# A change to a kernel

A Trainium2 kernel in raw Bass. Each change is traced through the code before it is run; then its result is given, and at the end why.

## The inputs

From the reference program:

~~~python
D_MODEL = 1024
BATCH = 1
SEQ = 1024
DEPTH = 2
DEC_BATCH = 8
DEC_SEQ = 4
PAST_LEN = 2048
PAGE_SIZE = 128
HEAD_DIM = 64
SSD_HEADS = 8
SSD_INNER = SSD_HEADS * HEAD_DIM
SSD_GROUPS = 2
SSD_STATE = 64
SSD_CONV_W = 4
SSD_CONV_DIM = SSD_INNER + 2 * SSD_GROUPS * SSD_STATE
SSD_CHUNK = 128
ATT_HEADS = 4
ATT_WIDTH = ATT_HEADS * HEAD_DIM
IDX_HEADS = 4
IDX_DIM = 64
TOPK_MAX = 256
Q_BLOCK = 128
ROPE_THETA = 10000.0
CC_GROUPS = 4
CC_WIDTH = CC_GROUPS * HEAD_DIM
CC_CONV_W = 31
MIX_WIDTH = SSD_INNER + ATT_WIDTH + CC_WIDTH
D_FF = 2816
FFN_CONV_W = 3
ALPHA = (2 * DEPTH) ** 0.25
BETA = (8 * DEPTH) ** -0.25
EPS = 1e-5
IN_SIZES = (SSD_INNER, SSD_CONV_DIM, SSD_HEADS,
            ATT_WIDTH, ATT_WIDTH, ATT_WIDTH,
            IDX_HEADS * IDX_DIM, IDX_DIM, IDX_HEADS,
            2 * CC_WIDTH)
D_IN = sum(IN_SIZES)
kernel_name = 'hybrid_ssd_dsa_conformer_decoder_step'
~~~

The reference program's inputs, by name, type and shape:

~~~text
x_prompt: float32 [1, 1024, 1024]
x_sample: float32 [8, 4, 1024]
cache_k: float32 [160, 2, 128, 4, 64]
cache_v: float32 [160, 2, 128, 4, 64]
cache_kidx: float32 [160, 2, 128, 64]
page_table: int32 [8, 16]
state_ssm: float32 [8, 2, 8, 64, 64]
state_ssd_conv: float32 [8, 2, 3, 768]
state_cc_conv: float32 [8, 2, 30, 256]
state_ffn_conv: float32 [8, 2, 2, 5632]
ln0_g: float32 [1024]
ln0_b: float32 [1024]
w_in: float32 [2, 1024, 2892]
ssd_conv_w: float32 [2, 4, 768]
ssd_conv_b: float32 [2, 768]
ssd_dt_bias: float32 [2, 8]
ssd_a_log: float32 [2, 8]
ssd_d: float32 [2, 8]
ssd_norm_g: float32 [2, 512]
cc_conv_w: float32 [2, 31, 256]
cc_conv_b: float32 [2, 256]
cc_ln_g: float32 [2, 256]
cc_ln_b: float32 [2, 256]
w_out: float32 [2, 1024, 1024]
ln1_g: float32 [2, 1024]
ln1_b: float32 [2, 1024]
ffn_w_up: float32 [2, 1024, 5632]
ffn_conv_w: float32 [2, 3, 5632]
ffn_conv_b: float32 [2, 5632]
ffn_w_down: float32 [2, 2816, 1024]
ln2_g: float32 [2, 1024]
ln2_b: float32 [2, 1024]
~~~

## The kernel

This version passes the check below. Parts that the changes do not touch are left out, as marked.

~~~python
from contextlib import ExitStack
import numpy as np
import concourse.bass as bass
from concourse import mybir
F32 = mybir.dt.float32
I32 = mybir.dt.int32
BF16 = mybir.dt.bfloat16
F16 = mybir.dt.float16
F32R = mybir.dt.float32r
ALU = mybir.AluOpType
ACT = mybir.ActivationFunctionType
AX = mybir.AxisListType
D_MODEL, SEQ, DEPTH, DEC_BATCH, DEC_SEQ, PAST_LEN, PAGE = 1024, 1024, 2, 8, 4, 2048, 128
# ... lines 14 to 16 left out
ATT_HEADS, IDX_HEADS, TOPK = 4, 4, 256
CC_WIDTH, CC_W, D_FF, FFN_W = 256, 31, 2816, 3
ALPHA, EPS = (2 * DEPTH) ** 0.25, 1e-5
P = 128
NS = DEC_BATCH * DEC_SEQ
TOK = SEQ + NS
KT = D_MODEL // P
PAGES = PAST_LEN // PAGE
NCHUNK = SEQ // P
# ... lines 26 to 32 left out
QUARTERS = 4
# ... lines 34 to 36 left out
T_KI, T_QI, T_XBC, T_GATE, T_GLU, T_Z, T_K, T_Q, T_V = 0, 1, 3, 9, 11, 13, 17, 19, 21
N_IN = 23
DT_ROW, WI_ROW = 64, 96
# ... lines 40 to 46 left out
V_RMSG, V_D = _cols(4), _cols(4)
# ... lines 48 to 53 left out
for _n, _w in (("ident", P), ("causal", P), ("causalT", P), ("tri", P), ("rot", P), ("dup", P), ("rotdup", P), ("swap", P),
               ("causalT_s", NS), ("tri_s", NS), ("block_s", NS), ("newmask", NS), ("rep", P), ("quarter", P), ("qsel", 4), ("below", 7), ("surplus", 7), ("repT", NS),
               ("hsel", IDX_HEADS), ("bsel", DEC_BATCH), ("cos", TOK), ("sin", TOK)):
    CONSTS[_n] = (_c, _w)
    _c += _w
NCONST = _c
def seg(width):
    h = width - 1
# ... lines 62 to 71 left out
IN_ORDER = [T_GATE, T_GLU, T_GATE + 1, T_GLU + 1] + list(range(T_XBC, T_GATE)) + list(range(T_Z, N_IN))
# ... lines 73 to 90 left out
JOB = {name: n for n, name in enumerate(JOBS)}
# ... lines 92 to 99 left out
LOADS += [(_k, _g) for _k in ("key", "value") for _g in range(STREAM)]
# ... lines 101 to 103 left out
for _n, _name in enumerate(LOADS):
    SLOTS[_name] = _n % NSLOT
    _sum[_n % NSLOT] += {"kidx": 256, "key": 64, "value": 64}.get(_name[0], 16)
    ARRIVED[_name] = _sum[_n % NSLOT]
SPLIT = [n for n in JOBS if n[0] in ("out", "up", "down")]
NORM_TILES = {"cc": 2}
BLOCKS = [(i, h) for i in range(NCHUNK) for h in range(ATT_HEADS)]
TURNED_AT, WEIGHED_AT = 4, 7
def turns_of_pair(p):
# ... lines 113 to 118 stand in the diff
def values_of_pair(p):
    return range(max(3 * (p - WEIGHED_AT), 0), min(max(3 * (p - WEIGHED_AT) + 3, 0), STREAM))
SCORED = [(i, t, k, min(512, (i + 1) * P - k)) for i in range(2, NCHUNK) for t in range(2) for k in range(0, (i + 1) * P, 512)]
SCANNED = (3, 4, 5, 6, 7)
SCAN_SCALE = 2.0 ** 24
BITS_OF_JOB = {_j: 2 for _j in range(T_XBC, T_K + 1)}
# ... lines 125 to 127 left out
CHUNKS = [(c * P, P) for c in range(NCHUNK)] + [(SEQ, NS)]
# ... lines 129 to 131 left out
def build(nc, xT, w_in, w_out, w_up, w_down, vec, ln0, const, pages, cache_k, cache_v, cache_kidx,
          ssm_in, ssd_in, cc_in, ffn_in, yT, kT_out, v_out, ki_out, ssm_p, ssm_s, ssd_out, cc_out, ffn_out):
    ctx = ExitStack()
    with ctx:
# ... lines 136 to 143 left out
        X, X_PARTS = sb_twice("X", [P, KT, TOK])
        MIX, MIX_PARTS = sb_twice("MIX", [P, KT, TOK])
# ... lines 146 to 156 left out
        PS = ctx.enter_context(nc.psum_tensor("PS", [P, 8 * 512], F32))
        def c(name, rows=P):
            at, w = CONSTS[name]
            return CONST[0:rows, at:at + w]
        def v(col, rows=slice(0, P)):
            return VEC[rows, col:col + 1]
# ... lines 163 to 173 left out
        QT = view(2, TOK)
# ... lines 175 to 177 left out
        DTT = view(NCHUNK + 1, SSD_HEADS)
        WIT = view(NCHUNK + 1, IDX_HEADS)
        qi_at = at[0]
        QI = view(2, TOK)
# ... lines 182 to 187 left out
        SEL = view(n_sel)
# ... lines 189 to 197 left out
        XBC = view(6, SSD_LEN)
# ... lines 199 to 220 left out
        QIS, WMAT = spare[:, 0:n_qis], spare[:, n_qis:n_qis + n_wmat].rearrange("p (q m) -> p q m", m=P)
# ... lines 222 to 224 left out
        SCAN_ASIDE = [view((i + 1) * P // 2).bitcast(BF16) for i in SCANNED]
# ... lines 226 to 230 left out
        DA, NCUM, WS = (view(NCHUNK + 1, SSD_HEADS) for _ in range(3))
        XDT, XW = view(SSD_HEADS, HEAD), view(SSD_HEADS, HEAD)
        YT = XDT.rearrange("p a b -> p (a b)").rearrange("p (t l) -> p t l", t=4)
        E2, CE = view(4, P), view(4, P)
        HP = view(4, HEAD)
        KQ = view(DEC_BATCH, 2, 32)
# ... lines 237 to 242 left out
        FRESH = view(QUADS, NS)
        IDENT16, CAUSAL16, CAUSAL16_S = (view(n // 2).bitcast(BF16) for n in (P, P, NS))
        HS = MIX[:, 4:6, :].rearrange("p a b -> p (a b)")[:, 0:DEC_BATCH * 256].rearrange(
            "p (b j d) -> p b j d", b=DEC_BATCH, j=4)
        at[0] = xbc_at
        SC = [view(SEQ) for _ in range(3)] + [aside]
        PROBT = view(4, SEQ)
        NMAX, RSUM = view(len(BLOCKS)), view(len(BLOCKS))
        REPQ = view(QUADS, P)
        SMAXES, SMAX = view(QUADS, QUARTERS + 1), view(QUADS)
        SSUMS, SSUM = view(QUADS, QUARTERS + 1), view(QUADS)
        assert at[0] <= kept
        at[0] = qi_at
        PRT = view(PAGES + 1, P)
        OUTS = view(QUADS, 256)
# ... lines 258 to 274 left out
        TOTAL, SQUARES, SUMSQ, RSTD = view(THIRDS, THIRD), view(2, THIRD), view(2, THIRD), view(THIRDS, THIRD)
        at[0] = ln_at + THIRDS * THIRD
        FOUR_SQUARES = view(4, THIRD)
# ... lines 278 to 306 left out
        tot = {n: sem("third_" + n) for n in ("sum", "mean", "centred", "squared", "taken", "var", "rstd", "inverse",
                                              "scaled", "out")}
        opening = {n: sem("opening_" + n) for n in ("mean", "centred", "squared", "taken", "var", "rstd", "inverse",
# ... lines 310 to 318 left out
        ssd = {n: sem("ssd_" + n) for n in ("da", "cum", "seg", "ws", "turned", "taken", "scores", "sums", "decay",
                                            "weighed", "y", "h", "state", "masked", "first_group")}
        att = {n: sem("att_" + n) for n in ("scores", "inverted", "masked", "exp", "normed", "turned", "copied", "out",
                                            "out_read")}
        rms = {n: sem("gated_norm_" + n) for n in ("squared", "summed", "std", "inverse", "spread", "scaled")}
# ... lines 324 to 340 left out
        def load_index_pages(eng, layer, g, first, n):
            dst = index_pages(g)
            done = kidx_apart[KEPT_APART.index(g)] if g in KEPT_APART else loaded[SLOTS[("kidx", g)]]
            for start in range(first, first + n, 4):
                for j, page in enumerate(page_numbers(eng, BY_SAMPLE, 16 * g + start, 4), start):
                    eng.dma_start(dst[:, j * HEAD:(j + 1) * HEAD], cache_kidx[page, layer, :, :]).then_inc(done, 16)
# ... lines 347 to 353 left out
        class Steps:
            def __init__(self, eng, s):
                self.eng, self.sem, self.n = eng, s, 0
            def mark(self, ins):
                ins.then_inc(self.sem, 1)
# ... lines 359 to 362 left out
            def then_wait(self, ins):
                ins.then_inc(self.sem, 1)
                self.n += 1
                self.eng.wait_ge(self.sem, self.n)
        class Stages:
            def __init__(self, eng):
                self.eng, self.n = eng, 0
            def end(self):
# ... lines 371 to 379 left out
        def bank(b, n=512, rows=slice(0, P)):
            return PS[rows, 512 * b:512 * b + n]
# ... lines 382 to 424 left out
        def _(sp):
            for t in range(THIRDS):
                sp.dma_start(third_of(MIX[:, :, :], t), third_of(xT, t)).then_inc(x_loaded[t], 16)
            for dst, src in ((LN0[:, :], ln0), (CONST[:, :], const), (PT[:, 0:ROWS], pages)):
                sp.dma_start(dst, src).then_inc(const_loaded, 16)
# ... lines 430 to 435 left out
            with sp.Fori(0, DEPTH) as layer:
# ... lines 437 to 445 left out
                def store(dst, src):
                    sp.dma_start(dst, src).then_inc(stored, 16)
# ... lines 448 to 513 left out
        def _(pool):
# ... lines 515 to 520 left out
            with pool.Fori(0, DEPTH) as layer:
# ... lines 522 to 553 left out
                pool.tensor_copy(IDENT16, c("ident"))
# ... lines 555 to 559 left out
                def square_gated(q):
                    first, w = CHUNKS[GATED[q][0]][0], sum(CHUNKS[ch][1] for ch in range(*GATED[q]))
                    if q >= 2:
                        pool.wait_ge(rms["summed"], q - 1)
                    gated = MIX[:, 0:4, first:first + w]
                    pool.tensor_tensor(GATED_SQUARES[q % 2][:, :, 0:w], gated, gated, ALU.mult).then_inc(rms["squared"], 1)
                for n, (i, h) in enumerate(BLOCKS):
                    if n % 2 == 0 and n // 2 < len(GATED):
                        square_gated(n // 2)
                    pool.wait_ge(att["inverted"], n + 1)
                    s = SC[n % 4][:, 0:(i + 1) * P]
                    pool.tensor_scalar(s, s, RSUM[:, n:n + 1], 1.0, ALU.mult, ALU.mult).then_inc(att["normed"], 1)
# ... lines 572 to 605 left out
        def _(pe):
# ... lines 607 to 630 left out
            def split_third(n, dst, wh, wl, moving, t, await_moving=None):
# ... lines 632 to 681 left out
            with pe.Fori(0, DEPTH) as layer:
# ... lines 683 to 768 left out
                turned = len(SCORED)
# ... lines 770 to 846 left out
                def open_chunk(ch):
                    first, L = CHUNKS[ch]
# ... lines 849 to 852 left out
                    for t in range(4):
                        mm = pe.transpose(bank(0, rows=rows)[:, t * P:(t + 1) * P], XBC[:, t, cols], c("ident"))
                    mm.then_inc(ssd["turned"], 1)
                    tri = c("tri_s", L)[:, 0:L] if last else c("tri")
                    mask = CAUSAL16_S[rows, 0:L] if last else CAUSAL16
                    if ch == 0:
                        pe.wait_ge(pool_step, 3)
                    for half in range(2):
                        by_head = bank(3 + half - 1, 512, rows).rearrange("p (j t) -> p j t", t=P)[:, :, 0:L]
                        pe.matmul(by_head, IDENT16[rows, 0:L], mask.unsqueeze(1).broadcast_to([L, 4, L]),
                                  start=True, stop=False, skip_group_check=True)
                    for h in range(SSD_HEADS):
                        pe.matmul(bank(2 + h // 4, 512, rows)[:, (h % 4) * P:(h % 4) * P + L],
                                  DA[rows, ch, h:h + 1].broadcast_to([L, L]), tri, start=False, stop=True,
                                  skip_group_check=True)
                    for j in range(4):
                        for h in (j, 4 + j):
                            r = slice((h // 4) * 64, (h // 4) * 64 + 64)
                            mm = pe.matmul(bank(4, 512, r)[:, j * P:j * P + L],
                                           DA[rows, ch, h:h + 1].broadcast_to([L, 64]), tri, start=True, stop=True)
                    mm.then_inc(ssd["sums"], 1)
                    pe.wait_ge(ssd["state"] if ch else ssd["seg"], max(ch, 1))
                    pe.matmul(bank(1, 512, rows)[:, 256:256 + L], XBC[0:SSD_STATE, 4, cols], XBC[0:SSD_STATE, 5, cols],
                              start=True, stop=True).then_inc(ssd["first_group"], 1)
                    pe.transpose(bank(1, P, rows), XBC[:, 4, cols], c("ident"))
                    pe.wait_ge(ssd["first_group"], 2 * ch + 1)
                    pe.matmul(bank(1, 512, rows)[:, 384:384 + L], XBC[SSD_STATE:P, 4, cols], XBC[SSD_STATE:P, 5, cols],
                              start=True, stop=True).then_inc(ssd["scores"], 1)
                def close_chunk(ch):
                    first, L = CHUNKS[ch]
                    rows, last = slice(0, L), ch == NCHUNK
                    pe.wait_ge(ssd["weighed"], ch + 1)
                    def y(h):
                        return bank(5, 512, slice(h % 2 * 64, h % 2 * 64 + 64))[:, h // 2 * P:h // 2 * P + L]
                    for h in range(SSD_HEADS):
                        pe.matmul(y(h), XDT[rows, h, :], DEC[rows, h, 0:L], start=h < 2, stop=False, skip_group_check=True)
                    def from_state(g):
                        gr = slice(g * 64, g * 64 + 64)
                        for j in range(4):
                            h = 4 * g + j
                            if not last:
                                mm = pe.matmul(y(h), HP[gr, j, :], CE[gr, j, 0:L], start=False, stop=True,
# ... lines 895 to 922 left out
                    close_chunk(ch)
                    if ch < NCHUNK:
                        open_chunk(ch + 1)
                stage.end()
                def scores(p):
                    i, t = divmod(p, 2)
# ... lines 929 to 935 stand in the diff
                        for odd in range(2):
                            r = slice(odd * HEAD, odd * HEAD + HEAD)
# ... lines 938 to 955 stand in the diff
                        for odd in range(2):
                            h = 2 * t + odd
                            mm = pe.matmul(bank(6, 512, slice(odd * HEAD, odd * HEAD + HEAD))[:, t * P:(t + 1) * P],
                                           VTOK[:, s, h * HEAD:(h + 1) * HEAD],
                                           PROBT[:, h, s * P:(s + 1) * P], start=s == 0, stop=s == i,
                                           skip_group_check=True)
                    mm.then_inc(att["out"], 1)
# ... lines 963 to 976 left out
                def turn_sample(m):
                    if m == 0:
                        pe.wait_ge(smp["chosen"], 2 * QUARTERS + 1)
                    else:
                        pe.wait_ge(smp["copied"], m)
                    pe.wait_ge(smp["exp"], m + 1 if m < 2 * QUARTERS else 2 * QUARTERS + QUADS)
                    if m < 2 * QUARTERS:
                        quad, q = divmod(m, QUARTERS)
                        for j in range(4):
                            s = 4 * q + j
                            mm = pe.transpose(bank(7)[:, j * P:(j + 1) * P], PAST[quad][:, s * P:(s + 1) * P], c("ident"))
                    else:
                        for quad in range(QUADS):
                            mm = pe.transpose(bank(7, 512, slice(0, NS))[:, quad * P:(quad + 1) * P], FRESH[:, quad, :],
                                              c("ident"))
                    mm.then_inc(smp["turned"], 1)
                def weigh_fresh():
                    pe.wait_ge(smp["copied"], 2 * QUARTERS + 1)
# ... lines 995 to 1009 left out
                def sum_squares(q):
                    pe.wait_ge(rms["squared"], q + 1)
                    for n, ch in enumerate(range(*GATED[q])):
                        L = CHUNKS[ch][1]
                        for t in range(4):
                            mm = pe.matmul(bank(1, 512, slice(0, L))[:, ch:ch + 1], GATED_SQUARES[q % 2][:, t, n * P:n * P + L],
                                           MEAN[SSD_INNER][:, :], start=t == 0, stop=t == 3, skip_group_check=True)
                    mm.then_inc(rms["summed"], 1)
# ... lines 1018 to 1024 stand in the diff
                def sample_steps(p):
                    if 1 <= p <= len(GATED):
                        yield lambda: sum_squares(p - 1)
                    if p < TURNED_AT:
                        for m in range(3 * p, min(3 * p + 3, 9)):
                            yield lambda m=m: add_choice(m)
                    for m in turns_of_pair(p):
                        yield lambda m=m: turn_sample(m)
                    if p == WEIGHED_AT:
                        yield weigh_fresh
                    for g in values_of_pair(p):
# ... lines 1036 to 1055 stand in the diff
                        mm = pe.transpose(bank(4)[:, (2 * quad + t) * P:(2 * quad + t + 1) * P],
                                          OUTS[:, quad, t * P:(t + 1) * P], c("ident"))
                mm.then_inc(smp["out"], 1)
                stage.end()
                def mixed(k):
                    return HIGH[:, k, :], MIX_PARTS[:, k, :]
                def normed(k):
# ... lines 1063 to 1065 left out
                for t in range(THIRDS):
                    for i, j in enumerate(BY_THIRD):
# ... lines 1068 to 1075 left out
                def up_third(u, t):
                    name, n = ("up", u), JOB[("up", u)]
                    pe.wait_ge(w_low, u + 1)
                    mm = split_third(n, thirds(n)[:, t, :], WHIGH[:, (WHOLE + u) % 2, :], RING_PARTS[:, SLOTS[name], :], normed, t,
# ... lines 1080 to 1090 left out
                for m in range(WHOLE + 2, len(SPLIT)):
                    name = SPLIT[m]
                    if name[0] == "up":
                        split_product(m, normed)
# ... lines 1095 to 1103 left out
        def _(act):
            def copy(dst, src):
                return act.activation(dst, src, ACT.Copy)
            def high_part(m):
# ... lines 1108 to 1112 left out
                copy(WHIGH[:, m % 2, 0:w], ring(name)[:, 0:w]).then_inc(w_high, 1)
# ... lines 1114 to 1122 left out
            def ln_squares(name, t, ks):
                q, sems = LN_FIRST[name] + t, ln_sems(name)
                for k in ks:
                    act.wait_ge(sems["centred"], KT * q + k + 1)
                    if name == "ln1":
                        used = {0: 7 * q - 1, 1: 7 * q, 2: 7 * q + 1}.get(k, 7 * q + max(k - 2, 1))
                        dst = SQUARES[:, k % 2, :]
                    else:
                        used = 7 * q + k - 3 if k >= 4 else 7 * q + min(k, 2) - 2 if t else 0
                        dst = FOUR_SQUARES[:, k % 4, :]
# ... lines 1133 to 1136 left out
                    act.activation(dst, ln_src(name, k, t), ACT.Square).then_inc(sems["squared"], 1)
# ... lines 1138 to 1141 left out
            def ln_out_parts(name, t, ks, gcol, bcol, params, high=None):
                q, sems = LN_FIRST[name] + t, ln_sems(name)
                for k in ks:
                    act.wait_ge(sems["scaled"], KT * q + k + 1)
# ... lines 1146 to 1170 left out
            with act.Fori(0, DEPTH) as layer:
# ... lines 1172 to 1185 left out
                def project(n):
# ... lines 1187 to 1211 left out
                    else:
                        dst = (T0 if j == T_KI else QI[:, j - T_QI, :] if j < T_XBC
                               else KTL[:, j - T_K, :] if j < T_Q else QT[:, j - T_Q, :])
                        if n < 2:
                            copy(in_thirds(dst), thirds(n)).then_inc(f, 1)
                        else:
                            copy(dst, job_psum(n)).then_inc(f, 1)
# ... lines 1219 to 1232 left out
                stage.end()
                def copy_turned_index(g):
                    act.wait_ge(tr_full, g + 1)
                    copy(KXT[g // half_stream][:, g % half_stream, :], bank(5 + g % 2, 2 * P)).then_inc(tr_copied[1], 1)
                for n, (i, t, k, w) in enumerate(SCORED):
# ... lines 1238 to 1254 left out
                stage.end()
                scanned_bits = 0
                for n in range(N_IDX, N_A):
                    project(n)
                    for _ in range(BITS_OF_JOB.get(JOBS[n][-1], 0) if JOBS[n][0] == "in" else 0):
# ... lines 1260 to 1263 left out
                        for s, i in enumerate(SCANNED):
                            w = (i + 1) * P
                            ins = act.activation(SCAN_ASIDE[s][:, 0:w], SEL[:, SEL_AT[i]:SEL_AT[i] + w], ACT.Sign,
                                                 bias=SCAN_TRIED[:, s:s + 1], scale=SCAN_SCALE,
                                                 accum_out=SCAN_SUM[:, s:s + 1])
                        ins.then_inc(scan_counted, 1)
                stage.end()
                def copy_keys(k):
                    g, half = divmod(k, 2)
                    act.wait_ge(k_turned, k + 1)
                    copy(ring(("key", g))[:, half * 512:(half + 1) * 512], key_bank(k)).then_inc(k_copied, 1)
                def key_tick(k):
# ... lines 1276 to 1278 left out
                    if k % 2 and g >= 0 and (g + 1) % 4 == 0 and g < STREAM:
                        quad, q = divmod(g // 4, QUARTERS)
                        act.wait_ge(k_used, g + 1)
                        copy(PAST[quad][:, q * QKEYS:(q + 1) * QKEYS], bank(7)).then_inc(k_kept, 1)
                    if k in FRESH_TICKS:
                        act.wait_ge(k_fresh, FRESH_TICKS.index(k) + 1)
                        copy(FRESH[:, FRESH_TICKS.index(k), :], bank(7, NS)).then_inc(k_kept, 1)
# ... lines 1286 to 1288 left out
                for ch, (first, L) in enumerate(CHUNKS):
                    rows = slice(0, L)
# ... lines 1291 to 1294 left out
                    for h in range(SSD_HEADS):
                        act.activation(DEC[rows, h, 0:L], bank(2 + h // 4, 512, rows)[:, (h % 4) * P:(h % 4) * P + L],
                                       ACT.Exp, bias=NCUM[rows, ch, h:h + 1])
                    act.activation(E2[:, :, 0:L], bank(4).rearrange("p (j t) -> p j t", t=P)[:, :, 0:L],
                                   ACT.Exp).then_inc(ssd["decay"], 1)
                    for k in range(8 * ch, min(8 * ch + 8, FRESH_TICKS[-1] + 1)):
                        key_tick(k)
                stage.end()
                def exp(n):
                    i, h = BLOCKS[n]
                    keys = (i + 1) * P
# ... lines 1306 to 1318 stand in the diff
                    if m < 2 * QUARTERS:
                        quad, q = divmod(m, QUARTERS)
                        part, total = PAST[quad][:, q * QKEYS:(q + 1) * QKEYS], SSUMS[:, quad, q:q + 1]
                    else:
                        quad = m - 2 * QUARTERS
                        part, total = FRESH[:, quad, :], SSUMS[:, quad, QUARTERS:]
                    act.activation(part, part, ACT.Exp, bias=SMAX[:, quad:quad + 1], accum_out=total).then_inc(smp["exp"], 1)
                def copy_sample(m):
                    act.wait_ge(smp["turned"], m + 1)
                    if m == 0:
                        act.wait_ge(stored, 16 * 9)
                    if m < 2 * QUARTERS:
                        quad, q = divmod(m, QUARTERS)
                        dst = PRT[:, 4 * q:4 * q + 4, quad * 64:quad * 64 + 64]
                        src = bank(7).rearrange("p (s b x) -> p s b x", s=4, x=32)[:, :, :, 0:16]
                        copy(dst.rearrange("p s (b x) -> p s b x", x=16), src).then_inc(smp["copied"], 1)
                    else:
# ... lines 1336 to 1349 stand in the diff
                        act.wait_ge(rms["summed"], len(GATED))
                        act.activation(RSTD_BY_TOKEN[:, 0:NCHUNK], bank(1, NCHUNK), ACT.Sqrt, bias=EPSC[:, :])
                        act.activation(RSTD_BY_TOKEN[0:NS, NCHUNK:], bank(1, 512, slice(0, NS))[:, NCHUNK:NCHUNK + 1],
                                       ACT.Sqrt, bias=EPSC[0:NS, :]).then_inc(rms["std"], 1)
                stage.end()
                def ln1_outs(t, ks):
                    ln_out_parts("ln1", t, ks, V_LN1G, V_LN1B, VEC, HIGH)
                high_part(0)
                for k in range(KT):
                    copy(HIGH[:, k, :], MIX[:, k, :]).then_inc(in_high, 1)
                    if k == 1:
                        high_part(1)
                for i in range(len(BY_THIRD)):
                    act.wait_ge(wout_loaded[i], 16)
                    copy(WOUT_HIGH[:, i, :], WOUT[:, i, :]).then_inc(wout_high, 1)
# ... lines 1365 to 1379 left out
                for m in range(WHOLE, len(SPLIT)):
                    name = SPLIT[m]
                    n, i = JOB[name], name[1]
                    if name[0] == "up":
# ... lines 1384 to 1386 left out
                        copy(u[:, FFN_H:FFN_H + 2 * THIRD].rearrange("p (a b) -> p a b", a=2), ps[:, 0:2, :])
                        copy(u[:, FFN_H + 2 * THIRD:FFN_S0], ps[:, 2, 0:SEQ - 2 * THIRD])
                        copy(samples(u[:, FFN_S0:], FFN_SEG, FFN_H, DEC_SEQ), by_sample(ps[:, 2, SEQ - 2 * THIRD:])
# ... lines 1390 to 1394 left out
                    if name[0] == "up" and i % 2:
                        t = i // 2
                        act.wait_ge(hid_done, t + 1)
                        copy(HIDH[:, t % NHID, :], HID[:, t % NHID, :]).then_inc(hid_high, 1)
            ln_all("ln2", V_LN2G, V_LN2B, VEC)
        @block.vector
        def _(dve):
# ... lines 1402 to 1417 left out
            def add_up(total, first, own, k, following):
                ins = dve.tensor_tensor(total, first if k == 1 else total, following, ALU.add)
                if k == KT - 1:
                    ins.then_inc(tot["sum"], 1)
                else:
                    own.then_wait(ins)
# ... lines 1424 to 1429 left out
            def ln_inverse(name, t):
                q, sems = LN_FIRST[name] + t, ln_sems(name)
                dve.wait_ge(sems["rstd"], q + 1)
                dve.reciprocal(RSTD[:, t, :], RSTD[:, t, :]).then_inc(sems["inverse"], 1)
                dve.wait_ge(sems["inverse"], q + 1)
            def ln_scale(name, t, k):
                s = ln_src(name, k, t)
                dve.tensor_tensor(s, s, RSTD[:, t, :], ALU.mult).then_inc(ln_sems(name)["scaled"], 1)
# ... lines 1438 to 1453 left out
            with dve.Fori(0, DEPTH) as layer:
# ... lines 1455 to 1459 left out
                def convolve_by_taps(acc, src, taps, col, done):
                    w = acc.shape[-1]
                    step.then_wait(dve.tensor_scalar(acc, src[:, 0:w], v(col), None, ALU.mult))
                    for k in range(1, taps):
                        ins = dve.scalar_tensor_tensor(out=acc, in0=src[:, k:k + w], scalar=v(col + k), in1=acc,
                                                       op0=ALU.mult, op1=ALU.add)
                        if k < taps - 1:
                            step.then_wait(ins)
                            yield w / 960
                    ins.then_inc(done, 1)
# ... lines 1470 to 1492 left out
                def project(n):
# ... lines 1494 to 1525 left out
                    elif name[0] == "turn":
                        await_full(dve, n)
                        for rows, ch, a, w in ((P, slice(0, NCHUNK), 0, NCHUNK * P),
# ... lines 1529 to 1531 left out
                            ins = dve.tensor_scalar(WIT[0:rows, ch, :], t[:, :, WI_ROW:WI_ROW + IDX_HEADS],
                                                    IDX_HEADS ** -0.5, None, ALU.mult)
                        ins.then_inc(free[n % 2], 1)
# ... lines 1535 to 1569 left out
                def spread_queries():
# ... lines 1571 to 1573 left out
                    for h in range(IDX_HEADS):
                        for half in range(2):
# ... lines 1576 to 1578 left out
                            ins = dve.tensor_copy(qis[r, :, h * DEC_SEQ:(h + 1) * DEC_SEQ], by_sample(src))
                    ins.then_inc(smp["q"], 1)
# ... lines 1581 to 1583 left out
                    for q in range(QUARTERS):
                        ins = dve.tensor_scalar(WMAT[:, q, :].rearrange("p (s q) -> p s q", q=QUARTERS)[:, :, q], c("repT"),
                                                WCOL[:, 4:5], None, ALU.mult)
                    ins.then_inc(smp["wmat"], 1)
                def copy_turned(g):
                    dve.wait_ge(tr_full, g + 1)
                    dve.tensor_copy(KXT[g // half_stream][:, g % half_stream, :], bank(5 + g % 2, 2 * P)
                                    ).then_inc(tr_copied[0], 1)
                spread_queries()
                for n, (i, t, k, w) in enumerate(SCORED):
# ... lines 1594 to 1597 left out
                    for odd in range(2):
                        relu = RELU[:, (n % 2) * SEQ + odd * 512:(n % 2) * SEQ + odd * 512 + w]
                        wt = WIT[:, i, 2 * t + odd:2 * t + odd + 1]
                        if t == 0 and odd == 0:
                            ins = dve.tensor_scalar(sel, relu, wt, None, ALU.mult)
                        else:
                            ins = dve.scalar_tensor_tensor(out=sel, in0=relu, scalar=wt, in1=sel, op0=ALU.mult, op1=ALU.add)
                        if odd == 0:
                            step.then_wait(ins)
                    ins.then_inc(idx_added, 1)
# ... lines 1608 to 1739 left out
                for rows, chs in ((P, slice(0, NCHUNK)), (NS, slice(NCHUNK, NCHUNK + 1))):
                    ins = dve.scalar_tensor_tensor(out=DA[0:rows, chs, :], in0=DTT[0:rows, chs, :], scalar=-1.0,
                                                   in1=EXPA[0:rows, :].unsqueeze(1).broadcast_to([rows, chs.stop - chs.start, SSD_HEADS]),
                                                   op0=ALU.mult, op1=ALU.mult)
                ins.then_inc(ssd["da"], 1)
                dve.wait_ge(pool_step, 2)
                for h in range(ATT_HEADS):
                    r, t = slice((h % 2) * HEAD, (h % 2) * HEAD + HEAD), h // 2
                    ins = dve.tensor_copy(KQ[r, :, t, h * DEC_SEQ:(h + 1) * DEC_SEQ], by_sample(QT[r, t, SEQ:TOK]))
                ins.then_inc(smp["kq"], 1)
# ... lines 1750 to 1756 left out
                for ch, (first, L) in enumerate(CHUNKS):
                    cols, rows, last = slice(first, first + L), slice(0, L), ch == NCHUNK
                    dve.wait_ge(ssd["turned"], ch + 1)
                    if ch:
                        step.wait(gated)
                    step.then_wait(dve.tensor_tensor(XDT[rows, :, :], bank(0, 512, rows).rearrange("p (h d) -> p h d", d=HEAD),
                                                     DTT[rows, ch, :].unsqueeze(2).broadcast_to([L, SSD_HEADS, HEAD]), ALU.mult))
                    if ch == 0:
                        dve.wait_ge(ssd["ws"], 1)
                    dve.tensor_tensor(XW[rows, :, :], XDT[rows, :, :],
                                      WS[rows, ch, :].unsqueeze(2).broadcast_to([L, SSD_HEADS, HEAD]), ALU.mult
# ... lines 1768 to 1772 left out
                    for g in range(2):
                        d = DEC[rows, 4 * g:4 * g + 4, 0:L]
                        cb = bank(1, 512, rows)[:, 256 + 128 * g:256 + 128 * g + L]
                        dve.tensor_tensor(d, d, cb.unsqueeze(1).broadcast_to([L, 4, L]), ALU.mult)
                    dve.tensor_tensor(CE[:, :, 0:L], XBC[:, 5, cols].unsqueeze(1).broadcast_to([P, 4, L]),
                                      E2[:, :, 0:L], ALU.mult).then_inc(ssd["weighed"], 1)
# ... lines 1779 to 1782 left out
                    if not last:
                        step.then_wait(dve.tensor_tensor(HP[:, :, :], HP[:, :, :],
                                                         E2[:, :, L - 1:L].broadcast_to([P, 4, HEAD]), ALU.mult))
# ... lines 1786 to 1788 left out
                    for t in range(4):
                        ins = dve.scalar_tensor_tensor(out=YT[:, t, 0:L], in0=XBC[:, t, cols], scalar=v(V_D + t),
                                                       in1=bank(5)[:, t * P:t * P + L], op0=ALU.mult, op1=ALU.add)
                    step.then_wait(ins)
                    y = MIX[:, 0:4, cols]
                    gated = step.mark(dve.tensor_tensor(y, y, YT[:, :, 0:L], ALU.mult))
                    if not last:
                        spend(4, aside)
                    else:
# ... lines 1798 to 1803 left out
                        for j in range(4):
                            e = E2[:, j, 0:NS].rearrange("p (b t) -> p b t", t=DEC_SEQ)[:, :, DEC_SEQ - 1:DEC_SEQ]
                            ins = dve.tensor_tensor(HS[:, :, j, :], HS[:, :, j, :],
                                                    e.broadcast_to([P, DEC_BATCH, HEAD]), ALU.mult)
                        step.then_wait(ins)
# ... lines 1809 to 1812 left out
                stage.end()
                def invert(n):
                    dve.wait_ge(att["exp"], n + 1)
                    dve.reciprocal(RSUM[:, n:n + 1], RSUM[:, n:n + 1]).then_inc(att["inverted"], 1)
                def mask(n):
                    i, h = BLOCKS[n]
                    keys = (i + 1) * P
# ... lines 1820 to 1826 stand in the diff
                                                 ).then_inc(att["masked"], 1)
                    else:
                        if i:
                            dve.tensor_scalar(s[:, 0:keys - P], ps[:, 0:keys - P], -1.0, None, ALU.mult)
                        step.then_wait(dve.scalar_tensor_tensor(
                            out=s[:, keys - P:], in0=ps[:, keys - P:], scalar=-1.0, in1=c("causal"),
                            op0=ALU.mult, op1=ALU.subtract))
                        dve.tensor_reduce(NMAX[:, n:n + 1], s, AX.X, ALU.min).then_inc(att["masked"], 1)
                def take_out(i):
                    dve.wait_ge(att["out"], 2 * (i + 1))
                    if i == 0:
                        dve.wait_ge(stored, 16 * 9)
                    ins = dve.tensor_copy(MIX[:, 4:6, i * P:(i + 1) * P], bank(6, 2 * P).rearrange("p (t q) -> p t q", t=2))
                    ins.then_inc(att["out_read"], 1)
                def select_quarter(q):
                    src = c("quarter").rearrange("p (b x) -> p b x", x=16)
                    dst = REPQ.rearrange("p q (b x) -> p (q b) x", x=32)[:, :, 0:16]
                    dve.tensor_scalar(dst, src, c("qsel")[:, q:q + 1], None, ALU.mult).then_inc(smp["repq"], 1)
# ... lines 1845 to 1857 left out
                def largest_of_sample():
                    for quad in range(QUADS):
                        ins = dve.tensor_reduce(SMAXES[:, quad, QUARTERS:], FRESH[:, quad, :], AX.X, ALU.max)
                    step.then_wait(ins)
                    dve.tensor_reduce(SMAX, SMAXES, AX.X, ALU.max, negate=True).then_inc(smp["max"], 1)
                def invert_gated():
# ... lines 1864 to 1874 stand in the diff
                select_quarter(0)
                for n in range(len(BLOCKS)):
                    mask(n)
                    if n % 2:
                        invert(n - 1)
                        invert(n)
                    for m in range(3 * (n // 2) + 2 * (n % 2), min(3 * (n // 2) + 2 + n % 2, 9)):
                        add_choice(m)
                    if n == 6:
                        largest_of_sample()
# ... lines 1885 to 1898 stand in the diff
                dve.wait_ge(v_used, STREAM)
                for quad in range(QUADS):
                    ins = dve.tensor_scalar(OUTS[:, quad, :], bank(7)[:, quad * 256:(quad + 1) * 256], SSUM[:, quad:quad + 1],
                                            None, ALU.mult)
                ins.then_inc(smp["outs"], 1)
                dve.wait_ge(smp["out"], 1)
# ... lines 1905 to 1910 left out
                stage.end()
# ... lines 1912 to 1967 left out
                for t in range(THIRDS):
                    normed = ln1_third(t - 1) if t else iter(())
                    for i, j in enumerate(BY_THIRD):
# ... lines 1971 to 2084 left out
    first = np.zeros((DEPTH, D_MODEL, P), np.float32)
# ... lines 2086 to 2161 left out
~~~

## The check

Each version is built for the chip and then run in the instruction-level simulator with its race detector on. The run must end, and the outputs must be finite and agree with the reference within bounds. A version can fail by a data race, a semaphore race, a deadlock, NaN or inf, wrong values, a read of memory that it has not written, or a refusal by the build. The simulator fills memory that was never written with NaN and refuses most reads of bytes that still belong to an earlier tile.

## Change 1, to the kernel above

~~~diff
--- before.py
+++ after.py
@@ -113,6 +113,9 @@
     return range(max(3 * (p - TURNED_AT), 0), min(max(3 * (p - TURNED_AT) + 3, 0), 9))
 def exps_of_pair(p):
     return range(max(4 * (p - TURNED_AT + 1), 0), min(max(4 * (p - TURNED_AT + 1) + 4, 0), 2 * QUARTERS + QUADS))
+PIECES = [(_n, _s, min(_s + 4, BLOCKS[_n][0] + 1)) for _n in range(len(BLOCKS)) for _s in range(0, BLOCKS[_n][0] + 1, 4)]
+PIECES_OF = [[_q for _q, _piece in enumerate(PIECES) if _piece[0] == _n] for _n in range(len(BLOCKS))]
+PIECES_TO = [_of[-1] + 1 for _of in PIECES_OF]
 GATED = [(2 * _q, 2 * _q + 2) for _q in range(NCHUNK // 2)] + [(NCHUNK, NCHUNK + 1)]
 INVERTED_AT = len(GATED) + 1
 assert INVERTED_AT < NCHUNK - 1
@@ -929,7 +932,7 @@
                     if p:
                         pe.wait_ge(att["masked"], 2 * p)
                     if p == NCHUNK:
-                        pe.wait_ge(rms["scaled"], 1)
+                        pe.wait_ge(rms["scaled"], 2)
                     keys = (i + 1) * P
                     for k in range(0, keys, 512):
                         w = min(512, keys - k)
@@ -938,18 +941,19 @@
                             mm = pe.matmul(bank(2 * odd + k // 512, w), QT[r, t, i * P:(i + 1) * P],
                                            KTL[r, t, k:k + w], start=True, stop=True)
                     mm.then_inc(att["scores"], 1)
-                def turn_block(n):
-                    i, h = BLOCKS[n]
-                    pe.wait_ge(att["normed"], n + 1)
-                    if n >= 1:
-                        pe.wait_ge(att["copied"], n)
-                    for s in range(i + 1):
-                        mm = pe.transpose(bank(4 + s // 4)[:, (s % 4) * P:(s % 4 + 1) * P],
-                                          SC[n % 4][:, s * P:(s + 1) * P], c("ident"))
+                def turn_piece(q):
+                    n, first, end = PIECES[q]
+                    if first == 0:
+                        pe.wait_ge(att["normed"], n + 1)
+                    if q >= 2:
+                        pe.wait_ge(att["copied"], q - 1)
+                    for key in range(first, end):
+                        mm = pe.transpose(bank(4 + q % 2)[:, (key - first) * P:(key - first + 1) * P],
+                                          SC[n % 4][:, key * P:(key + 1) * P], c("ident"))
                     mm.then_inc(att["turned"], 1)
                 def weigh(p):
                     i, t = divmod(p, 2)
-                    pe.wait_ge(att["copied"], 2 * p + 2)
+                    pe.wait_ge(att["copied"], PIECES_TO[2 * p + 1])
                     if t == 0 and i >= 1:
                         pe.wait_ge(att["out_read"], i)
                     for s in range(i + 1):
@@ -1018,7 +1022,7 @@
                 def spread_rstd():
                     pe.wait_ge(rms["inverse"], 1)
                     for ch, (first, L) in enumerate(CHUNKS):
-                        dst = bank((3, 5, 1)[ch // 4])[:, ch % 4 * P:ch % 4 * P + L]
+                        dst = bank((3, 1)[ch // 4])[:, ch % 4 * P:ch % 4 * P + L] if ch < NCHUNK else bank(6)[:, 256:256 + L]
                         mm = pe.matmul(dst, RSTD_BY_TOKEN[0:L, ch:ch + 1].broadcast_to([L, P]), c("ident", L)[:, 0:L],
                                        start=True, stop=True, skip_group_check=True)
                     mm.then_inc(rms["spread"], 1)
@@ -1036,20 +1040,22 @@
                         yield lambda g=g: weigh_values(g)
                 n_pairs = len(BLOCKS) // 2
                 for p in range(n_pairs + 2):
-                    aside_steps = sample_steps(p)
+                    aside_steps = list(sample_steps(p))
+                    turned = 1 <= p <= n_pairs
+                    if turned:
+                        for q in PIECES_OF[2 * p - 2]:
+                            turn_piece(q)
                     if p < n_pairs:
                         scores(p)
-                    for now in list(aside_steps):
+                    if turned:
+                        for q in PIECES_OF[2 * p - 1]:
+                            turn_piece(q)
+                    for now in aside_steps:
                         now()
-                    if p == NCHUNK + 1:
-                        pe.wait_ge(rms["scaled"], 2)
-                    if 1 <= p <= n_pairs:
-                        turn_block(2 * p - 2)
-                        turn_block(2 * p - 1)
                     if p == INVERTED_AT:
                         spread_rstd()
-                    if p >= 2:
-                        weigh(p - 2)
+                    if 1 <= p <= n_pairs:
+                        weigh(p - 1)
                 pe.wait_ge(smp["outs"], 1)
                 for quad in range(QUADS):
                     for t in range(2):
@@ -1306,13 +1312,12 @@
                     act.wait_ge(att["masked"], n + 1)
                     act.activation(SC[n % 4][:, 0:keys], SC[n % 4][:, 0:keys], ACT.Exp, bias=NMAX[:, n:n + 1], scale=-1.0,
                                    accum_out=RSUM[:, n:n + 1]).then_inc(att["exp"], 1)
-                def copy_turned(n):
-                    i, h = BLOCKS[n]
-                    keys = (i + 1) * P
-                    act.wait_ge(att["turned"], n + 1)
-                    if n >= 4:
+                def copy_piece(q):
+                    n, first, end = PIECES[q]
+                    act.wait_ge(att["turned"], q + 1)
+                    if n >= 4 and first == 0:
                         act.wait_ge(att["out"], n // 2 - 1)
-                    copy(PROBT[:, h, 0:keys], bank(4, keys)).then_inc(att["copied"], 1)
+                    copy(PROBT[:, BLOCKS[n][1], first * P:end * P], bank(4 + q % 2, (end - first) * P)).then_inc(att["copied"], 1)
                 def exp_sample(m):
                     if m == 0:
                         act.wait_ge(smp["max"], 1)
@@ -1336,14 +1341,14 @@
                         src = bank(7, 256, slice(0, NS)).rearrange("p (b x) -> p b x", x=32)[:, :, 0:16]
                         copy(PRT[0:NS, PAGES, :].rearrange("p (b x) -> p b x", x=16), src).then_inc(smp["copied"], 1)
                 for p in range(len(BLOCKS) // 2 + 1):
+                    if p >= 1:
+                        for q in PIECES_OF[2 * p - 2] + PIECES_OF[2 * p - 1]:
+                            copy_piece(q)
                     for n in (2 * p, 2 * p + 1):
                         if n < len(BLOCKS):
                             exp(n)
                     for m in turns_of_pair(p):
                         copy_sample(m)
-                    if p >= 1:
-                        copy_turned(2 * p - 2)
-                        copy_turned(2 * p - 1)
                     for m in exps_of_pair(p):
                         exp_sample(m)
                     if p == len(GATED):
@@ -1820,7 +1825,7 @@
                     s, ps = SC[n % 4][:, 0:keys], bank(2 * (n % 2), keys)
                     dve.wait_ge(att["scores"], n // 2 + 1)
                     if n >= 4:
-                        dve.wait_ge(att["turned"], n - 3)
+                        dve.wait_ge(att["turned"], PIECES_TO[n - 4])
                     if i >= 2:
                         dve.tensor_tensor_reduce(out=s, in0=ps, in1=SEL[:, SEL_AT[i]:SEL_AT[i] + keys], scale=-1.0,
                                                  scalar=-BIG, op0=ALU.add, op1=ALU.min, accum_out=NMAX[:, n:n + 1]
@@ -1864,11 +1869,11 @@
                     dve.wait_ge(rms["std"], 1)
                     dve.reciprocal(RSTD_BY_TOKEN[:, 0:NCHUNK], RSTD_BY_TOKEN[:, 0:NCHUNK])
                     dve.reciprocal(RSTD_BY_TOKEN[0:NS, NCHUNK:], RSTD_BY_TOKEN[0:NS, NCHUNK:]).then_inc(rms["inverse"], 1)
-                def scale_gated(first, width, b):
+                def scale_gated(first, width, spread):
                     dve.wait_ge(rms["spread"], 1)
                     for t in range(4):
                         y = MIX[:, t, first:first + width]
-                        ins = dve.scalar_tensor_tensor(out=y, in0=y, scalar=v(V_RMSG + t), in1=bank(b, width),
+                        ins = dve.scalar_tensor_tensor(out=y, in0=y, scalar=v(V_RMSG + t), in1=spread,
                                                        op0=ALU.mult, op1=ALU.mult)
                     return ins
                 dve.wait_ge(pool_step, 4)
@@ -1885,14 +1890,13 @@
                     if n == 2 * INVERTED_AT:
                         invert_gated()
                     elif n == 2 * INVERTED_AT + 1:
-                        scale_gated(SEQ, NS, 1)
-                        scale_gated(0, SEQ // 2, 3).then_inc(rms["scaled"], 1)
+                        scale_gated(SEQ, NS, bank(6, 512)[:, 256:256 + NS])
+                        scale_gated(0, SEQ // 2, bank(3)).then_inc(rms["scaled"], 1)
                     elif n == 2 * INVERTED_AT + 3:
-                        scale_gated(SEQ // 2, SEQ // 2, 5).then_inc(rms["scaled"], 1)
-                    if n >= 8 and n % 4 == 0:
-                        take_out(n // 4 - 2)
-                for i in (NCHUNK - 2, NCHUNK - 1):
-                    take_out(i)
+                        scale_gated(SEQ // 2, SEQ // 2, bank(1)).then_inc(rms["scaled"], 1)
+                    if n >= 7 and n % 4 == 3:
+                        take_out(n // 4 - 1)
+                take_out(NCHUNK - 1)
                 dve.wait_ge(smp["exp"], 2 * QUARTERS + QUADS)
                 step.then_wait(dve.tensor_reduce(SSUM, SSUMS, AX.X, ALU.add))
                 step.then_wait(dve.reciprocal(SSUM, SSUM))
~~~

### Trace

1. The hunks, in order.
- Module level: `PIECES`, `PIECES_OF` and `PIECES_TO` cut each block into pieces of at most four 128-key tiles.
- `scores`: at `p == NCHUNK` the wait becomes `rms["scaled"]` >= 2.
- `turn_piece`: banks 4 and 5 alternate by `q % 2`. It waits on `normed` and `copied`, and `att["turned"]` now counts pieces. `weigh` waits for `PIECES_TO[2*p+1]`.
- `spread_rstd`: chunks 0-3 go to bank 3, 4-7 to bank 1, and the sample chunk to bank 6 columns 256:288.
- PE loop: turn, scores, turn, aside steps, spread, `weigh(p - 1)`. The old `scaled` wait at `NCHUNK + 1` is gone.
- ACT: `copy_piece` replaces `copy_turned` and moves ahead of the `exp` calls.
- DVE `mask`: waits for `PIECES_TO[n - 4]`.
- DVE `scale_gated`: takes an access pattern; its sources are banks 6, 3 and 1.
- DVE `take_out`: moves to `n % 4 == 3`, with index `n//4 - 1`.

2. Piece arithmetic. For n=0..15, i is at most 3, so each block has one piece and `PIECES_TO[n] = n+1`. For n=16..31 there are two pieces: block 16 has q=16 (tiles 0-3) and q=17 (tile 4), and `PIECES_TO[31] = 48`. A piece is at most 512 fp32, which is one bank. `PROBT[:, h, first*P:end*P]` receives exactly the width of the source bank slice.

3. Can a turn overwrite an uncopied bank? Piece q uses the bank of piece q-2. `if q >= 2: pe.wait_ge(att["copied"], q - 1)` means pieces 0 to q-2 are copied. For q=17 this is 16 copies, so piece 15 in bank 5 has been read. The last, q=47, waits for 46 copies. This closes.

4. Can `SC[n % 4]` or `PROBT` be overwritten early? `mask(n)` waits for every piece of n-4 to be turned: n=20 waits for 18, which covers q=16 and 17. `copy_piece` for block 20 waits for `out` >= 9, so pair 8, the previous user of those heads, is weighed. Piece q=1 of a block follows the first on the ACT queue, which is in order. Both close.

5. Deadlock with the new order? Take p=6. PE turns block 10, needing `normed` 11, which follows DVE `invert(10)` at n=11; that needs `exp(11)` at ACT trip 5. `scores(6)` waits for `masked` 12, met at n=11. ACT trip 6 copies blocks 10 and 11, both turned before the aside steps, then runs `exp(12)` and `exp(13)`, whose masks need `scores(6)`. No cycle appears.

6. `take_out` and `weigh`: `weigh(2i)` runs at PE trip 2i+1 and waits `out_read` >= i, given by `take_out(i-1)` at DVE n=4i+3. For i=7 that is n=31, whose mask needs `scores(15)`, issued earlier in the same PE trip 15. `take_out(6)` needs `out` 14, given by `weigh(13)` at trip 14. The wait can be met, and the final `take_out(7)` follows `weigh(15)` at trip 16.

7. The `scaled` wait. `scores(8)` is the first pair with keys=640, so the first to use banks 1 and 3. DVE raises `scaled` to 2 at n=15, needing only `scores(7)` and ACT trip 7, whose copies PE turned at trip 7. So banks 1 and 3 are released in time. The removed wait at trip 9 protected bank 5 from turns; the spread no longer uses bank 5. In bank 1, ACT's `Sqrt` read of the sums precedes `std`, DVE's `inverse`, and so the spread.

8. Bank 6: does the spread meet a reader or an open accumulation? At p=6 PE has already run `weigh(0)` to `weigh(4)`. `weigh(4)` waited for `out_read` 2, so `take_out(0)` and `(1)` are over, and `take_out(2)` needs `out` 6, after `weigh(5)`. The spread's `start=True` clears bank 6's written-bits, but `weigh(4)` is a finished group and its data stays. `weigh(5)` opens its own groups with `start=s == 0`, leaving columns 256:288 as data. Values are safe.

9. Does the DVE read of bank 6 meet a PE write? PE trip 6 issues `spread_rstd()`, which increments `rms["spread"]`, and directly afterwards `weigh(5)`. That call has t=1, so the branch `if t == 0 and i >= 1` with its `out_read` wait is skipped. Its only wait is `copied` >= `PIECES_TO[11]` = 12. It then writes bank 6 columns 128:256 on both 64-partition halves, for three values of s, which is six matmuls over all four quadrants.

10. On the other side, DVE at n=13 runs `scale_gated(SEQ, NS, bank(6, 512)[:, 256:256 + NS])`: wait `spread` >= 1, then four reads of bank 6 on all 128 partitions.
Could something put `weigh(5)` before the reads? At n=13 DVE passes `invert(13)`, hence `exp(13)`, which on ACT follows the copies of blocks 10 and 11. Those copies asked only for `out` >= 4, that is `weigh(3)`. The wait for `out` 6 is in `take_out(2)` at n=15, too late.
Could something put the reads before `weigh(5)`? `rms["scaled"]` is first awaited at PE trip 8. `copied` 12 does not depend on DVE's scaling, and DVE's earlier waits show those copies are done by then, so they do not hold PE back.
Neither order is enforced.

11. The columns are disjoint, 128:256 against 256:288. The Trainium skill's PSUM page says that a TensorE write and a VectorE read of one bank and quadrant at once collide even at disjoint columns, and must be guarded by bank. Both accesses cover all quadrants of bank 6. Previously the sample spread sat in bank 1, away from `weigh`, and the first half of `scaled` guarded it. The kernel's `first_group` wait in `open_chunk` likewise separates two row tiles writing bank 1.

12. Likelihood of a real overlap. `inverse` is raised at DVE n=12, and PE's nine spread matmuls run after it. As the spread ends, PE goes on to six matmuls in bank 6 while DVE becomes free to read it, so an overlap is plausible as well as unordered.

13. Remaining places. `list(sample_steps(p))` only collects lambdas, and their default arguments bind g and m. The name `turned` is reused as a flag after its earlier use as an index; lines 770-846 are left out, so later use cannot be checked. The final transposes into bank 4 follow `weigh(15)`, which waited for all 48 copies. Operands keep one PSUM tensor input per DVE instruction, so they are legal.

14. The piece pipeline, waits and values hold. The fault found is the sample spread in bank 6, read by DVE at n=13 with nothing ordering it against PE's `weigh(5)`. The forecast is a PSUM bank conflict. The doubt is whether the detector treats disjoint columns of a bank as conflicting; if it compares bytes only, nothing else found would fail.

Verdict before the run: it fails with a data race (chance of passing: 30 in 100).

### Result

The version failed with a data race.

~~~text
PsumBankConflict: PSUM bank conflict (core 0): DVE READ(PS) and the earlier PE WRITE(PS) both use PSUM bank 6, partitions 0-31, and nothing orders them: the earlier instruction is PE instruction #2043 and engine DVE is only synchronized with PE instructions through #2038.
Prior Instruction I-7599 :  PE Matmult out=[dt.float32@PS_set+3200:[[4096, 64], [1, 128]]] in=[dt.float32@WORK_set+21155:[[25576, 128], [1, 128]], dt.float32@WORK_set+4864:[[25576, 128], [1, 64]]] start_tensor_calc=False stop_tensor_calc=True tile_size=(128, 64) tile_position=(0, 0) 
Current Instruction I-17848 : DVE TensorScalarPtr wait:S[gated_norm_spread]>=1 out=[dt.float32@MIX_set+1024:[[8448, 128], [1, 32]]] in=[dt.float32@MIX_set+1024:[[8448, 128], [1, 32]], dt.float32@VEC_set+98:[[323, 128], [1, 1]], dt.float32@PS_set+3328:[[4096, 128], [1, 32]]] op0=AluOpType.mult reverse0=False op1=AluOpType.mult reverse1=False apply_transpose=False is_tensor_scalar_addr=False is_scalar_tensor_tensor=True is_tensor_tensor_scan=False negate_second_output=False 
~~~

## Trying a fix

Steps 9 and 10 found this: PE #2043 is a `weigh(5)` matmul writing bank 6, and the DVE read waits only for `spread`, known through #2038. Issuing `weigh(p - 1)` before `spread_rstd()` orders both; `weigh(6)` already waits for `out_read` 3, raised behind the reads.

~~~diff
--- before.py
+++ after.py
@@ -1053,8 +1053,8 @@
                     for now in aside_steps:
                         now()
+                    if 1 <= p <= n_pairs:
+                        weigh(p - 1)
                     if p == INVERTED_AT:
                         spread_rstd()
-                    if 1 <= p <= n_pairs:
-                        weigh(p - 1)
                 pe.wait_ge(smp["outs"], 1)
                 for quad in range(QUADS):
~~~

`spread` now follows `weigh(5)` on PE, so DVE's reads at n=13 are ordered after those matmuls. `weigh(5)` needs only 12 copies, so no cycle arises. The spread's `start=True` clears bits over finished sums and leaves their data for `take_out(2)`. Banks 1 and 3 remain guarded by `scaled` 2 before `scores(8)`. The remaining risk is a fault in left-out lines, or one hidden behind the first message. Chance of passing: 88 in 100.

The patched version passed the check.

The pass confirms that issuing `weigh(5)` before `spread_rstd()` gives the check the order it asked for; the patched version was not run on a chip. The swap cures the fault with no new wait and leaves the piece pipeline intact. It gives up the possible overlap of `weigh(5)` with DVE's scaling reads, since the spread now follows it on the PE queue.

## Why change 1 failed

The rule is that two engines' accesses to one PSUM bank and quadrant need an ordering, even at disjoint columns. It comes from the Trainium skill's PSUM page. Before the change the sample spread sat in bank 1, which `scores` first reaches at p=8, behind `scaled` >= 1.

A chip would be harmed when the accesses overlap: the page measures `PSUM_COLLISION` and wrong data for such pairs. Whether they overlap in this kernel was not measured on a chip.

The trace in hindsight. The forecast before the change's run was right. Steps 9 and 10 decided it, naming `weigh(5)` against the n=13 read; step 11 supplied the bank rule. Step 5 has a slip: "that needs `exp(11)` at ACT trip 5". `invert(10)` waits `att["exp"]` >= 11, which is met when `exp(10)` finishes, also in trip 5, so its no-cycle finding stands. The result settles the doubt in step 14: the detector objects although columns 128:256 and 256:288 are disjoint. Step 12's likelihood of overlap is an estimate that no run shows. Step 13 left the later use of `turned` to unprinted lines; the patched version keeps that name and passed. Its pass also bears out step 8: finished sums in bank 6 keep their data when the spread clears the written-bits.

To carry over. When a change moves a PSUM result into another bank, check that each access to it is ordered against every access that a different engine makes to the same bank and quadrant, even where the columns are disjoint. An existing wait can give that order if the signalling instruction is a compute instruction, such as the spread's last matmul here, and the other access stands before it in its engine's queue.
